# A change to a kernel

A Trainium2 kernel in raw Bass. Each change is traced through the code before it is run; then its result is given, and at the end why.

## The inputs

From the reference program:

~~~python
D_MODEL = 1024
BATCH = 1
SEQ = 256
DEPTH = 2
HEAD_DIM = 64
ATTN_WIDTH = D_MODEL // 2
N_Q_HEADS = ATTN_WIDTH // HEAD_DIM
N_KV_HEADS = 2
GQA_GROUP = N_Q_HEADS // N_KV_HEADS
KV_WIDTH = N_KV_HEADS * HEAD_DIM
WINDOW = 128
BLOCK = 128
N_BUCKETS = 32
MAX_DISTANCE = 128
SSM_GROUP_CH = 16
SSM_WIDTH = D_MODEL // 2
SSM_GROUPS = SSM_WIDTH // SSM_GROUP_CH
SSM_STATE = 64
DT_MIN = 1e-3
DT_MAX = 1e-1
N_BRANCHES = 2
IN_COLS = ATTN_WIDTH + 2 * KV_WIDTH + SSM_WIDTH + N_BRANCHES * D_MODEL
D_FF = 2816
N_EXPERTS = 8
TOP_K = 2
D_FF_EXPERT = 3584
N_DENSE = (DEPTH + 1) // 2
N_MOE = DEPTH // 2
PLE_DIM = 256
DEEPNORM_ALPHA = (2 * DEPTH) ** 0.25
DEEPNORM_BETA = (8 * DEPTH) ** -0.25
LN_EPS = 1e-5
NEG_INF = -1e30
kernel_name = "hybrid_swa_s5_moe_deepnorm"
~~~

The reference program's inputs, by name, type and shape:

~~~text
x: float32 [1, 256, 1024]
p: float32 [2, 1, 256, 256]
rel_bias: float32 [32, 8]
w_in: float32 [2, 1024, 3328]
attn_sinks: float32 [2, 8]
ssm_lambda_re: float32 [2, 32, 64]
ssm_lambda_im: float32 [2, 32, 64]
ssm_log_dt: float32 [2, 32]
ssm_b_re: float32 [2, 32, 64, 16]
ssm_b_im: float32 [2, 32, 64, 16]
ssm_c_re: float32 [2, 32, 16, 64]
ssm_c_im: float32 [2, 32, 16, 64]
ssm_d: float32 [2, 512]
w_glu: float32 [2, 512, 512]
b_glu: float32 [2, 512]
w_branch_attn: float32 [2, 512, 1024]
w_branch_ssm: float32 [2, 512, 1024]
w_out: float32 [2, 1024, 1024]
ln1_g: float32 [2, 1024]
ln1_b: float32 [2, 1024]
ffn_w_gate_up: float32 [1, 1024, 5632]
ffn_w_down: float32 [1, 2816, 1024]
moe_router: float32 [1, 1024, 8]
moe_w_gate_up: float32 [1, 8, 1024, 7168]
moe_w_down: float32 [1, 8, 3584, 1024]
ple_w_proj: float32 [2, 256, 1024]
ple_w_gate: float32 [2, 1024, 1024]
ln2_g: float32 [2, 1024]
ln2_b: float32 [2, 1024]
~~~

## The kernel

This version passes the check below. Parts that the changes do not touch are left out, as marked.

~~~python
from contextlib import ExitStack
import numpy as np
import concourse.bass as bass
from concourse import mybir
F32 = mybir.dt.float32
F32R = mybir.dt.float32r
I32 = mybir.dt.int32
U32 = mybir.dt.uint32
ALU = mybir.AluOpType
ACT = mybir.ActivationFunctionType
AX = mybir.AxisListType.X
P = 128
D = 1024
SEQ = 256
DEPTH = 2
KD = D // P
NB = SEQ // P
HEADS, HD, BUCKETS = 8, 64, 32
AW = 512
KA = AW // P
SG, SCH, SST = 32, 16, 64
CL = 4
NC = SEQ // CL
ST = SG * SST // P
DFF, DFE, NE, PLE = 2816, 3584, 8, 256
# ... lines 26 to 31 left out
FSTEPS = DFF // 256
ESTEPS = DFE // 512
PLAIN_UNITS = 22
DENSE_UNITS = 27
FFN_UNITS = 3 * FSTEPS
# ... lines 37 to 63 left out
def program(nc, x, xT_in, pT_in, relb, hot_in, const_in, sinks, lre_in, lim_in, ldt_in, bc_in,
# ... lines 65 to 67 left out
    with ctx:
        BASE, END = 16512, 229344
        top = [0]
        def place(name, shape, dt=F32, at=None):
# ... lines 72 to 77 left out
        def sem(name):
            return ctx.enter_context(nc.semaphore(name))
# ... lines 80 to 84 left out
        small = place("small", [P, 48, 32])
        pT = place("pT", [P, 2, SEQ])
        xT_at = top[0]
        xT = place("xT", [P, KD, SEQ])
# ... lines 89 to 99 left out
        def overlay(name, shape, dt=F32):
# ... lines 101 to 130 left out
        ident, iota = cst[:, 0:P], cst[:, P:2 * P]
# ... lines 132 to 144 left out
        gth = cut(16 * SEQ, 16, reset=0)
        qT = cut(4 * SEQ, 4)
        kT = cut(2 * SEQ, 2)
# ... lines 148 to 153 left out
        vw = cut(4 * 512, 4)
        cpow = cut(2 * ST * CL * 32, 2).rearrange("p r (a t c) -> p r a t c", a=ST, t=CL)
# ... lines 156 to 158 left out
        gin = cut(ST * 2 * P, ST, 2)
        shifted = cut(ST * SEQ, ST)
        turns = cut(2 * ST * NC, 2, ST)
        assert at[0] == RAW_AT
        raw = cut(4 * ST * SCH, 4, ST)
        assert at[0] <= ARENA // 8 * 8
        bpow = cut(2 * ST * P, 2, reset=prod_at).rearrange("p r (a k c) -> p r a k c", a=ST, k=CL)
        c0 = cut(2 * ST * 32, 2, ST, reset=pr_at)
        aT = cut(4 * SEQ, 4, reset=gin_at)
# ... lines 168 to 173 stand in the diff
        mtmp = vw[:, 2, :].rearrange("p (a b) -> p a b", a=2)
        rows = cut(HEADS * BIAS_W, HEADS, reset=0)
        relb_sb = cut(HEADS * P, HEADS)
        assert at[0] <= 16 * SEQ and BIAS_W <= ST * 32
# ... lines 178 to 181 left out
        PWR, PWI = 16, 24
# ... lines 183 to 197 left out
        bank = [psum[:, i, :] for i in range(8)]
        def halves(b):
            return bank[b][:, :].rearrange("p (a b) -> p a b", a=2)
        OUT_BANKS = (2, 3, 5, 6)
# ... lines 202 to 210 left out
        powers_ready, bias_banks = sem("powers_ready"), (7, 6, 5, 4)
        bias_ps, bias_row, bias_out = sem("bias_row_ready"), sem("bias_row_copied"), sem("bias_row_stored")
# ... lines 213 to 219 stand in the diff
        g_full = sem("gemm_group_full")
        g_free = [sem("gemm_bank0_free"), sem("gemm_bank1_free")]
        u_ready, bu_full, bu_free = sem("u_ready"), sem("bu_full"), sem("bu_free")
# ... lines 223 to 225 left out
        qk_ready = sem("qkv_ready")
# ... lines 227 to 242 left out
        def arrived(eng, u):
            eng.wait_ge(landed[u % RING], 16 * (u // RING + 1))
# ... lines 245 to 256 left out
        def split_used(eng, u, laps=0):
            eng.wait_ge(halves_used, split_index(u) + 1 + laps)
        def plain_used(eng, u):
            l, i = divmod(u, DENSE_UNITS + FFN_UNITS)
            if i < 18:
                eng.wait_ge(g_full, l * GEMM_GROUPS + PLAIN_GROUPS[i])
            elif i < PLAIN_UNITS - 1:
                eng.wait_ge(out_used, 3 * l + i - 17)
            else:
                eng.wait_ge(o_full, 3 * l + 2)
        def make_hi(eng, u, laps=0):
            n = split_index(u)
            eng.wait_ge(landed[u % RING], 16 * (u // RING + 1) + laps * 16)
            if n >= SPLIT:
                eng.wait_ge(halves_used, n - SPLIT + 1 + laps * RING)
            eng.activation(wh[:, u % SPLIT, :], ring[:, u % RING, :], ACT.Copy).then_inc(hi_ready, 1)
        def make_lo(eng, u, laps=0):
            eng.wait_ge(hi_ready, split_index(u) + 1 + laps * RING)
            eng.tensor_tensor(wl[:, u % SPLIT, :], ring[:, u % RING, :], wh[:, u % SPLIT, :].bitcast(F32),
                              ALU.subtract).then_inc(lo_ready, 1)
        class Chain:
            def __init__(self, eng, s):
                self.eng, self.sem, self.n, self.base = eng, s, 0, 0
            def link(self, ins):
# ... lines 281 to 286 stand in the diff
            for q in quarters:
                for k in range(CL):
                    ins = copy(dst[32 * k:32 * k + 32, 2 * g:2 * g + 2, q, :, k:CL], src[32 * q:32 * q + 32, 2 * g:2 * g + 2, :, 0:CL - k])
            ins.then_inc(done, 1)
        def dense_units(l):
# ... lines 292 to 295 left out
            wi = w_in[l]
# ... lines 297 to 306 left out
        def _(sp):
            for row, src in ((LDT, ldt_in), (LIM, lim_in), (LRE, lre_in)):
                sp.dma_start(small[:, row, :], src).then_inc(angle_dma, 16)
            sp.dma_start(xT[:], xT_in.rearrange("(k p) n -> p k n", p=P)).then_inc(xT_dma, 16)
# ... lines 311 to 322 left out
            def small_loads():
                sp.dma_start(raw.rearrange("p a b c -> p (a b c)"), bc_in[0]).then_inc(raw_dma, 16)
                sp.dma_start(cst[:], const_in[:, :]).then_inc(const_dma, 16)
                for dst, src in ((sm_d, d_in), (sm_hb, bglu_in), (sink, sinks)):
                    sp.dma_start(dst, src).then_inc(prep_in, 16)
# ... lines 328 to 334 left out
            for l in range(DEPTH):
                if l:
                    split_used(sp, PLAIN_UNITS)
                    sp.dma_start(raw.rearrange("p a b c -> p (a b c)"), bc_in[l]).then_inc(raw_dma, 16)
# ... lines 339 to 402 left out
        def _(pe):
# ... lines 404 to 431 left out
            for l in range(DEPTH):
                U, G = l * (DENSE_UNITS + FFN_UNITS), l * GEMM_GROUPS
# ... lines 434 to 436 left out
                def project(kind):
                    u, g = state["u"], state["g"]
# ... lines 439 to 449 stand in the diff
                        b = open_group(g + 1)
                        for t in range(NB):
                            for k in range(KD):
                                mm = pe.matmul(b[:, t * P:(t + 1) * P], xT[:, k, t * P:(t + 1) * P], w[:, k, P:2 * P],
                                               start=(k == 0), stop=(k == KD - 1))
                        mm.then_inc(g_full, 1)
                        state["g"] += 1
                    state["u"] += 1
                def turn_maps():
# ... lines 459 to 462 left out
                    for n in range(8):
                        if n >= 4:
                            pe.wait_ge(gin_ready, 8 * l + n - 3)
                        b = bank[4 + n % 4]
                        for t in range(2):
                            for ri in range(2):
# ... lines 469 to 481 stand in the diff
                    pe.wait_ge(gin_ready, 8 * (l + 1))
                    for s in shifted_ready:
                        pe.wait_ge(s, n + 1)
                    if b:
                        pe.wait_ge(bu_free, n)
                    for i in range(8):
                        u4 = shifted[:, 8 * b + i].rearrange("p (m t) -> p m t", t=CL)
                        for ri in range(2):
                            mm = pe.matmul(bank[2 + ri][:, i * NC:(i + 1) * NC], gin[:, 8 * b + i, ri, :], u4[:, :, CL - 1],
                                           start=True, stop=True)
# ... lines 492 to 498 stand in the diff
                    x = xs[b].rearrange("p r (i m) -> p r i m", m=NC)
                    for cc in range(2):
                        for q in range(4):
                            i = 4 * cc + q
                            pe.matmul(y[32 * q:32 * q + 32, cc * SEQ:(cc + 1) * SEQ], local[:, 8 * b + i], shifted[:, 8 * b + i],
                                      start=True, stop=False, skip_group_check=True)
                        for t in range(CL):
                            for ri in range(2):
                                for q in range(4):
                                    i = 4 * cc + q
                                    mm = pe.matmul(y5[32 * q:32 * q + 32, cc, 1:NC, t], cpow[:, ri, 8 * b + i, t], x[:, ri, i, 0:NC - 1],
                                                   start=False, stop=(t == CL - 1 and ri == 1), skip_group_check=True)
                    mm.then_inc(y_full, 1)
                def scores(i):
                    n, kv = i // 2, i % 2
                    if i == 0:
                        pe.wait_ge(qk_ready, 4 * (l + 1))
                    if 4 * l + i >= 1:
                        pe.wait_ge(pt_ready, 4 * l + i)
                    keys = SEQ if n else P
                    for j in range(4):
                        h = 4 * kv + j
                        q = HD * (h % 2)
                        mm = pe.matmul(halves(5 + j % 2)[:, j // 2, SEQ - keys:SEQ], qT[q:q + HD, h // 2, n * P:(n + 1) * P],
                                       kT[q:q + HD, kv, 0:keys], start=True, stop=True)
                    mm.then_inc(sc_full, 1)
                def transpose_probs(i):
                    n = i // 2
                    if i == 0:
                        pe.wait_ge(const_dma, 16)
                    pe.wait_ge(probs, 4 * l + i + 1)
                    for j in range(4):
                        for s in range(1 - n, 2):
                            mm = pe.transpose(bank[5 + j // 2][:, (2 * (j % 2) + s) * P:(2 * (j % 2) + s + 1) * P],
                                              lg[:, j, s * P:(s + 1) * P], ident)
                    mm.then_inc(pt_full, 1)
                def attend(i):
                    n, kv = i // 2, i % 2
                    pe.wait_ge(pt_ready, 4 * l + i + 1)
                    if 4 * l + i >= 1:
                        pe.wait_ge(a_ready, 4 * l + i)
                    for j in range(4):
                        blocks = range(1 - n, 2)
                        for s in blocks:
                            mm = pe.matmul(bank[7][HD * (j % 2):HD * (j % 2) + HD, (j // 2) * P:(j // 2 + 1) * P],
                                           vt[:, s - 1 + n, kv * HD:(kv + 1) * HD], pr[:, 2 * j + s, :],
                                           start=(s == blocks[0]), stop=(s == 1))
                    mm.then_inc(av_full, 1)
                project("u")
                if l == 0:
                    bias_rows(0)
                project("u")
# ... lines 551 to 569 stand in the diff
                transpose_probs(2)
                project("g")
                attend(2), scores(3)
# ... lines 573 to 628 left out
                pe.wait_ge(m_ready, KD * (l + 1))
# ... lines 630 to 649 left out
                if l == 1:
                    pe.wait_ge(rt_lo, 1)
                    pe.wait_ge(pp_read, 3)
                    dst = bank[0][0:NE, 0:SEQ]
# ... lines 654 to 731 left out
            def project(j, o, u, it):
                for kk in (0, 4):
                    pe.wait_ge(lo_ready, split_index(u) + 1 + it * EXPERT_UNITS)
                    for k in range(4):
                        mm = product(bank[HIDDEN_BANKS[j % 2][o]], xgh[:, kk + k, :], xgl[:, kk + k, :], u, 4, k, 0, 512,
                                     kk + k == 0, kk + k == KD - 1)
                    mm.then_inc(halves_used, 1)
                    u += 1
# ... lines 740 to 803 left out
        def _(act):
# ... lines 805 to 807 left out
            def copy_rows(turn):
                for n, b in enumerate(bias_banks):
                    h = 4 * turn + n
                    act.wait_ge(bias_ps, h + 1)
                    act.activation(rows[:, h, :], bank[b][:, 0:BIAS_W], ACT.Copy).then_inc(bias_row, 1)
            for l in range(DEPTH):
                G = l * GEMM_GROUPS
                gate = [0]
                def group(g):
                    act.wait_ge(g_full, G + g + 1)
                    return halves(g % 2)
                def gates():
                    g = 6 + gate[0] if gate[0] < 7 else 15
                    act.activation(gth[:, 2 * gate[0]:2 * gate[0] + 2, :], group(g), ACT.Tanh, scale=0.5).then_inc(g_free[g % 2], 1)
                    gate[0] += 1
                def exp_probs(i):
                    act.wait_ge(soft_in, 2 * (4 * l + i + 1))
                    act.activation(esk, esk, ACT.Exp).then_inc(soft_exp, 1)
                    for j in range(4):
                        part = lg[:, j, (1 - i // 2) * P:]
                        ins = act.activation(part, part, ACT.Exp, bias=neg_mx[:, j:j + 1], accum_out=den[:, j:j + 1])
                    ins.then_inc(soft_exp, 1)
                def copy_probs(i):
                    act.wait_ge(pt_full, 4 * l + i + 1)
                    if 4 * l + i >= 1:
                        act.wait_ge(av_full, 4 * l + i)
                    n = i // 2
                    for j in range(2):
                        src = bank[5 + j][:, :].rearrange("p (h s n) -> p h s n", h=2, s=2)
                        dst = pr[:, 4 * j:4 * j + 4, :].rearrange("p (h s) n -> p h s n", h=2)
                        ins = act.activation(dst[:, :, 1 - n:, :], src[:, :, 1 - n:, :], ACT.Copy)
                    ins.then_inc(pt_ready, 1)
                def copy_attended(i):
                    n, kv = i // 2, i % 2
                    act.wait_ge(av_full, 4 * l + i + 1)
                    src = bank[7][:, 0:2 * P].rearrange("p (c n) -> p c n", c=2)
                    act.activation(aT[:, 2 * kv:2 * kv + 2, n * P:(n + 1) * P], src, ACT.Copy).then_inc(a_ready, 1)
                for g in (0, 1):
                    act.activation(uT[:, 2 * g:2 * g + 2, :], group(g), ACT.Copy).then_inc(u_ready, 1)
                    act.wait_ge(u_ready, 2 * l + g + 1)
# ... lines 848 to 882 stand in the diff
                    g = 13 + m // 2
                    act.wait_ge(g_full, G + g + 1)
                    ins = act.activation(uT[:, m, :], bank[g % 2][:, (m % 2) * SEQ:(m % 2 + 1) * SEQ], ACT.Tanh,
                                         bias=sm_hb[:, 4 * l + m:4 * l + m + 1], scale=0.5)
                    ins.then_inc(glu_th, 1)
                    if m % 2:
                        act.wait_ge(glu_th, 4 * l + m + 1)
                        act.nop().then_inc(g_free[g % 2], 1)
                copy_probs(3), gates(), copy_attended(3)
                U = l * (DENSE_UNITS + FFN_UNITS) + PLAIN_UNITS
                act.wait_ge(m_ready, KD * (l + 1))
                act.wait_ge(pt_dma, 16 * (l + 1))
                act.activation(pTh[:], pT[:], ACT.Copy).then_inc(pT_hi, 1)
                make_hi(act, U), make_hi(act, U + 1)
                def turned(b):
                    for q in range(2):
                        act.wait_ge(t_full, 4 * l + 2 * b + q + 1)
                        src = bank[OUT_BANKS[2 * b + q]][:, :].rearrange("p (k n) -> p k n", k=4)
                        act.activation(xTh[:, 4 * q:4 * q + 4, b * P:(b + 1) * P], src, ACT.Copy).then_inc(xT_hi, 1)
                def copy_projection(b):
                    split_used(act, U)
                    act.wait_ge(ln_ready, 2 * NB * l + b + 1)
                    for o in range(2):
                        ins = act.activation(xa[:, b, o * 512:(o + 1) * 512], bank[(0, 1, 4, 7)[2 * b + o]][:, :], ACT.Copy, scale=0.5)
                    ins.then_inc(pp_read, 1)
                make_hi(act, U + 2)
                turned(0)
                if l == 1:
                    act.wait_ge(rt_dma, 16)
                    act.activation(rth[:], rt, ACT.Copy).then_inc(rt_hi, 1)
# ... lines 913 to 922 left out
                for b in (1, 0):
                    for o in (2 * b, 2 * b + 1):
                        ins = act.activation(pth[:, o, :], bank[OUT_BANKS[o]][:, :], ACT.Tanh, scale=0.5)
                    ins.then_inc(pg_th, 1)
                if l == 0:
# ... lines 928 to 932 left out
                    def hidden_hi(i, par):
# ... lines 934 to 936 left out
                        act.activation(hidh[:, par, :], hff[:], ACT.Copy).then_inc(hid_hi, 1)
                    V = U + 7
# ... lines 939 to 943 left out
                    with act.Fori(1, FSTEPS // 2) as m:
                        laps = m - 1
                        for t in range(2):
                            make_hi(act, V + 3 * t, laps)
                            hidden_tanh(2 * m + 1 + t, t)
                            make_hi(act, V + 3 * t + 1, laps)
                            hidden_hi(2 * m + 1 + t, t)
                            make_hi(act, V + 3 * t + 2, laps)
# ... lines 952 to 957 stand in the diff
                        b, q = i // 2, i % 2
                        src = bank[g % 2][:, :].rearrange("p (k n) -> p k n", k=4)
                        act.activation(xT[:, 4 * q:4 * q + 4, b * P:(b + 1) * P], src, ACT.Copy).then_inc(xT_ready, 1)
                        act.wait_ge(xT_ready, i + 1)
                        act.nop().then_inc(g_free[g % 2], 1)
# ... lines 963 to 965 left out
            def copy_gathered(x0, n0, it):
                for half in range(2):
# ... lines 968 to 972 left out
                    act.activation(xgh[:, 4 * half:4 * half + 4, :], b[:, :].rearrange("p (a b) -> p a b", a=4),
                                   ACT.Copy).then_inc(xg_ready, 1)
# ... lines 975 to 981 left out
            def hidden_hi(i, x, it):
                act.activation(hidh[:, i % 2, :], slot_group(x, it)[:, :], ACT.Copy).then_inc(hT_ready, 1)
            def expert(it, last):
# ... lines 985 to 988 left out
                act.activation(spread[:], slot_group(1, it)[:, 0:2 * P].rearrange("p (a b) -> p a b", a=2),
                               ACT.Copy).then_inc(spread_ready, 1)
                act.wait_ge(spread_ready, it + 1)
                act.nop().then_inc(x_free[1], 1)
# ... lines 993 to 1012 left out
                act.activation(ye[:, 512:1024], bank[3][:, :], ACT.Copy).then_inc(ye_ready, 1)
# ... lines 1014 to 1027 left out
        def _(pool):
# ... lines 1029 to 1032 left out
                    pool.wait_ge(ln_used, 2 * n)
                pool.dma_start(lnp[:], ln_in[n]).then_inc(ln_dma, 16)
# ... lines 1035 to 1088 stand in the diff
                    pool.dma_start(rt, router.rearrange("(k p) n -> p k n", p=P)).then_inc(rt_dma, 16)
                    root(2)
# ... lines 1091 to 1094 left out
        def _(dve):
# ... lines 1096 to 1132 left out
            dve.nop().then_inc(powers_ready, 1)
# ... lines 1134 to 1148 left out
            scratch_a, scratch_b = xb[:, 1, :], lg.rearrange("p a b -> p (a b)")
            def powers(l, n):
                wide = [P, ST, n, SCH]
                return (small[:, r:r + n, l * ST:(l + 1) * ST].rearrange("p k a -> p a k").unsqueeze(3).to_broadcast(wide)
# ... lines 1153 to 1159 stand in the diff
                t1, t2 = (t[:, 0:ST * n * SCH].rearrange("p (a k c) -> p a k c", a=ST, k=n) for t in (scratch_a, scratch_b))
                for rows_, cols_ in halves_of:
                    for ri in range(2):
                        dve.tensor_copy(bpow[rows_, ri, :, 0, cols_], raw[rows_, ri])
                dve.tensor_tensor(t1, br, lr, ALU.mult)
                link(dve.tensor_tensor(t2, bi, li, ALU.mult))
                for rows_, cols_ in halves_of:
                    link(dve.tensor_tensor(bpow[rows_, 0, :, 1:, cols_], t1[rows_], t2[rows_], ALU.subtract))
                dve.tensor_tensor(t1, br, li, ALU.mult)
                link(dve.tensor_tensor(t2, bi, lr, ALU.mult))
                for rows_, cols_ in halves_of:
# ... lines 1171 to 1177 stand in the diff
                dve.tensor_tensor(t[0], raw[:, 2], kr, ALU.mult)
                dve.tensor_tensor(t[1], raw[:, 3], ki, ALU.mult)
                dve.tensor_tensor(t[2], raw[:, 2], ki, ALU.mult)
# ... lines 1181 to 1190 stand in the diff
                dve.tensor_tensor(t1, cr, lr, ALU.mult)
                link(dve.tensor_tensor(t2, ci, li, ALU.mult))
                for rows_, cols_ in halves_of:
                    link(dve.tensor_tensor(cpow[rows_, 0, :, :, cols_], t1[rows_], t2[rows_], ALU.subtract))
                dve.tensor_tensor(t1, cr, li, ALU.mult)
                link(dve.tensor_tensor(t2, ci, lr, ALU.mult))
                for rows_, cols_ in halves_of:
# ... lines 1198 to 1204 stand in the diff
            link(dve.tensor_tensor(sm(NI), sm(RR), sm(SN), ALU.mult))
            link(dve.tensor_tensor(sm(DEN), sm(LRE), sm(LRE), ALU.mult))
# ... lines 1207 to 1218 left out
            dve.tensor_scalar(sm_hb, sm_hb, 0.5, None, ALU.mult).then_inc(params_ready, 1)
            def layer_norm(n, src, dst, b):
# ... lines 1221 to 1229 left out
                dve.tensor_tensor(dst[:, b, :], dst[:, b, :], lnp[:, 1, :], ALU.add).then_inc(ln_ready, 1)
                dve.wait_ge(ln_ready, NB * n + b + 1)
                dve.nop().then_inc(ln_used, 1)
            def add_input(l, blocks):
# ... lines 1234 to 1240 left out
                if 0 in blocks:
                    dve.nop().then_inc(res_ready, 1)
            def first_picks():
                for b in range(NB):
                    dve.tensor_scalar(pick[:, b, :], iota, posm[:, b, 0:1], None, ALU.is_equal)
                    ins = dve.tensor_scalar(pickw[:, b, :], iota, posm[:, b, 0:1], comb[:, b, 0:1], ALU.is_equal, ALU.mult)
                ins.then_inc(pick_ready, 1)
            def route():
# ... lines 1249 to 1256 left out
                dve.tensor_tensor(gts[:, 0:2], top[:, :, 1], top[:, :, 0], ALU.subtract).then_inc(soft_in, 1)
# ... lines 1258 to 1269 left out
                dve.nop().then_inc(sel_ready, 1)
            def assign_slots():
# ... lines 1272 to 1279 left out
                dve.nop().then_inc(routed, 1)
                dve.tensor_copy(npass[0:1, 0:1], cnt[0:1, 0:1]).then_inc(pass_ready, 1)
                dve.wait_ge(pass_ready, 1)
            for l in range(DEPTH):
# ... lines 1284 to 1295 stand in the diff
                    dve.tensor_tensor(prod[:, 0, :], re, co, ALU.mult)
                    dve.tensor_tensor(prod[:, 1, :], im, si, ALU.mult)
                    dve.tensor_tensor(prod[:, 2, :], im, co, ALU.mult)
                    dve.tensor_tensor(prod[:, 3, :], re, si, ALU.mult).then_inc(bu_free, 1)
# ... lines 1300 to 1302 left out
                    for i in range(8):
                        a = l * ST + 8 * b + i
                        for ri in range(2):
                            ins = dve.tensor_tensor_scan(vw[:, 2 + ri, i * NC:(i + 1) * NC], small[:, RHO, a:a + 1].to_broadcast([P, NC]),
                                                         vw[:, ri, i * NC:(i + 1) * NC], 0.0, ALU.mult, ALU.add)
                    link(ins)
                    dve.tensor_tensor(prod[:, 0, :], vw[:, 2, :], co, ALU.mult)
                    dve.tensor_tensor(prod[:, 1, :], vw[:, 3, :], si, ALU.mult)
                    dve.tensor_tensor(prod[:, 2, :], vw[:, 2, :], si, ALU.mult)
                    link(dve.tensor_tensor(prod[:, 3, :], vw[:, 3, :], co, ALU.mult))
# ... lines 1313 to 1318 stand in the diff
                    dve.wait_ge(sc_full, 4 * l + i + 1)
                    if l == 0 and i == 0:
                        dve.wait_ge(bias_dma, 16)
                    if 4 * l + i >= 1:
                        dve.wait_ge(pt_full, 4 * l + i)
                    for j in range(2):
                        h = 4 * kv + j
                        ins = dve.tensor_tensor(lg[:, j:4:2, o:], halves(5 + j)[:, :, o:], bias[:, h:h + 3:2, o:], ALU.add)
                    link(ins)
                    link(dve.tensor_reduce(mx, lg[:, :, o:], AX, ALU.max))
                    sk = sink[:, 8 * l + 4 * kv:8 * l + 4 * kv + 4]
                    link(dve.tensor_tensor(mx, mx, sk, ALU.max))
                    dve.tensor_tensor(esk, sk, mx, ALU.subtract).then_inc(soft_in, 1)
                    dve.tensor_scalar(neg_mx, mx, -1.0, None, ALU.mult).then_inc(soft_in, 1)
                def normalise(i):
                    o = (1 - i // 2) * P
                    dve.wait_ge(soft_exp, 2 * (4 * l + i + 1))
                    link(dve.tensor_tensor(den, den, esk, ALU.add))
                    link(dve.reciprocal(den, den))
                    dve.tensor_tensor(lg[:, :, o:], lg[:, :, o:], den.unsqueeze(2).to_broadcast([P, 4, SEQ - o]),
                                      ALU.mult).then_inc(probs, 1)
                def skip_terms(b):
                    dve.wait_ge(y_full, 2 * l + b + 1)
                    for cc in range(2):
                        ch = 2 * b + cc
# ... lines 1344 to 1359 stand in the diff
                for k in range(KD):
                    g = 16 + k
                    dve.wait_ge(g_full, G + g + 1)
                    a = bank[g % 2]
                    link(dve.scalar_tensor_tensor(out=mtmp[:, 0, :], in0=gth[:, k, :], scalar=1.0, in1=a[:, 0:SEQ],
# ... lines 1365 to 1367 left out
                    dve.nop().then_inc(g_free[g % 2], 1)
                    dve.tensor_tensor(mT[:, k, :], mtmp[:, 0, :], mtmp[:, 1, :], ALU.add).then_inc(m_ready, 1)
                    dve.wait_ge(m_ready, KD * l + k + 1)
                if l == 0:
                    dve.wait_ge(x_dma, 16)
                link(dve.tensor_scalar(xa[:], xa[:], ALPHA, None, ALU.mult))
# ... lines 1374 to 1379 stand in the diff
                    for o in range(2):
                        part = xa[:, b, o * 512:(o + 1) * 512]
# ... lines 1382 to 1384 left out
                    if b == 0:
                        make_lo(dve, U + 2)
                        if l == 1:
                            dve.wait_ge(rt_hi, 1)
                            dve.tensor_tensor(rtl[:], rt, rth[:].bitcast(F32), ALU.subtract).then_inc(rt_lo, 1)
                for i in range(4):
# ... lines 1391 to 1393 left out
                    dve.tensor_tensor(xTl[part], bank[OUT_BANKS[i]][:, :].rearrange("p (k n) -> p k n", k=4), xTh[part].bitcast(F32),
                                      ALU.subtract).then_inc(xT_lo, 1)
# ... lines 1396 to 1399 left out
                else:
# ... lines 1401 to 1406 left out
                    for s in x_free:
                        dve.nop().then_inc(s, 1)
                    dve.wait_ge(pg_th, 4)
                    dve.nop().then_inc(outer_added, 1)
# ... lines 1411 to 1416 left out
                def hidden_lo(i, par):
                    dve.wait_ge(hid_hi, i)
                    dve.tensor_tensor(hidl[:, par, :], hff[:], hidh[:, par, :].bitcast(F32), ALU.subtract).then_inc(h_ready, 1)
                    dve.wait_ge(h_ready, i)
                if l == 0:
                    V = U + 7
# ... lines 1423 to 1449 left out
            def picks(n):
                for b in range(NB):
                    slot = posm[:, b, bass.ds(n, 1)]
                    dve.tensor_scalar(pick[:, b, :], iota, slot, None, ALU.is_equal)
                    ins = dve.tensor_scalar(pickw[:, b, :], iota, slot, comb[:, b, bass.ds(n, 1)], ALU.is_equal, ALU.mult)
                ins.then_inc(pick_ready, 1)
            def gathered_lo(x0, n, it):
                for half in range(2):
                    dve.wait_ge(xg_ready, n + half + 1)
                    x = x0 + half
                    dve.tensor_tensor(xgl[:, 4 * half:4 * half + 4, :], bank[5 + x % 2][:, :].rearrange("p (a b) -> p a b", a=4),
                                      xgh[:, 4 * half:4 * half + 4, :].bitcast(F32), ALU.subtract).then_inc(xg_lo, 1)
                    dve.wait_ge(xg_lo, n + half + 1)
                    dve.nop().then_inc(x_free[x % 2], 1)
# ... lines 1464 to 1469 left out
            def hidden_lo(i, x, it):
                dve.wait_ge(hT_ready, it * ESTEPS + i + 1)
                dve.tensor_tensor(hidl[:, i % 2, :], bank[5 + x % 2][:, :], hidh[:, i % 2, :].bitcast(F32),
                                  ALU.subtract).then_inc(hT_lo, 1)
# ... lines 1474 to 1570 left out
~~~

## The check

Each version is built for the chip and then run in the instruction-level simulator with its race detector on. The run must end, and the outputs must be finite and agree with the reference within bounds. A version can fail by a data race, a semaphore race, a deadlock, NaN or inf, wrong values, a read of memory that it has not written, or a refusal by the build. The simulator fills memory that was never written with NaN and refuses most reads of bytes that still belong to an earlier tile.

## Change 1, to the kernel above

~~~diff
--- before.py
+++ after.py
@@ -168,6 +168,7 @@
         yT = cut(4 * SEQ, 4)
         mT = cut(KD * SEQ, KD)
         assert at[0] == gin_at + ST * 2 * P
+        ltmp = gth[:, 14:16, :].rearrange("p a b -> p (a b)")
         uT = xb[:, 0, :].rearrange("p (c n) -> p c n", c=4)
         xs = (xb[:, 1, :].rearrange("p (r n) -> p r n", r=2), vw[:, 0:2, :])
         ga, sT = (prod[:, 2 * i:2 * i + 2, :].rearrange("p a (t n) -> p (a t) n", t=2) for i in range(2))
@@ -213,7 +214,8 @@
         pt_dma, ln_dma, rt_dma, out_dma = sem("ple_input_landed"), sem("ln_landed"), sem("router_landed"), sem("out_stored")
         dve_step, pool_step, final_step = sem("vector_step"), sem("pool_step"), sem("vector_final_step")
         exp_in, exp_out = sem("prep_for_scalar"), sem("prep_from_scalar")
-        params_ready, turns_ready, raw_dma, zeroed = sem("params_ready"), sem("turns_ready"), sem("state_maps_landed"), sem("zeroed")
+        turns_used = sem("turns_used")
+        params_ready, turns_ready, raw_dma, zeroed = sem("params_ready"), sem("turns_ready"), sem("state_maps_landed"), [sem("zeroed_by_pool"), sem("zeroed_by_scalar")]
         bpow_ready, cpow_ready = sem("input_powers_ready"), sem("output_powers_ready")
         gin_full, gin_ready = sem("input_maps_turned"), sem("input_maps_ready")
         local_full, local_ready, shifted_ready = sem("local_maps_full"), sem("local_maps_ready"), [sem("shifted_by_scalar"), sem("shifted_by_pool")]
@@ -281,6 +283,25 @@
                 ins.then_inc(self.sem, 1)
                 self.n += 1
                 self.eng.wait_ge(self.sem, self.base + self.n)
+        def make_turns(eng, link, temps, l):
+            co, si = turns[:, 0], turns[:, 1]
+            eng.memset(co[:, :, 0:1], 1.0)
+            link(eng.memset(si[:, :, 0:1], 0.0))
+            for j in range(6):
+                k = 1 << j
+                n = min(ST, 256 // k)
+                for a in range(0, ST, n):
+                    s0 = l * ST + a
+                    wr = small[:, PWR + 2 + j, s0:s0 + n].unsqueeze(2).to_broadcast([P, n, k])
+                    wi = small[:, PWI + 2 + j, s0:s0 + n].unsqueeze(2).to_broadcast([P, n, k])
+                    t1, t2 = (t[:, 0:n * k].rearrange("p (a b) -> p a b", a=n) for t in temps)
+                    c_in, c_out, s_in, s_out = co[:, a:a + n, 0:k], co[:, a:a + n, k:2 * k], si[:, a:a + n, 0:k], si[:, a:a + n, k:2 * k]
+                    eng.tensor_tensor(c_out, c_in, wr, ALU.mult)
+                    eng.tensor_tensor(t1, s_in, wi, ALU.mult)
+                    eng.tensor_tensor(s_out, s_in, wr, ALU.mult)
+                    link(eng.tensor_tensor(t2, c_in, wi, ALU.mult))
+                    eng.tensor_tensor(c_out, c_out, t1, ALU.subtract)
+                    link(eng.tensor_tensor(s_out, s_out, t2, ALU.add))
         def shift_inputs(copy, g, quarters, done):
             src = uT.rearrange("p c (m t) -> p c m t", t=CL)
             dst = shifted.rearrange("p (c q) (m t) -> p c q m t", q=4, t=CL)
@@ -439,11 +460,10 @@
                     w = slot(u, KD)
                     arrived(pe, u)
                     b = open_group(g)
-                    for t in range(2):
-                        for q, m in ((0, HD), (HD, HD)) if kind == "kv" else ((0, P),):
-                            for k in range(KD):
-                                mm = pe.matmul(b[q:q + m, t * SEQ:(t + 1) * SEQ], w[:, k, t * m:(t + 1) * m], xT[:, k, :],
-                                               start=(k == 0), stop=(k == KD - 1))
+                    for t in range(1 if kind == "kv" else 2):
+                        for k in range(KD):
+                            mm = pe.matmul(b[:, t * SEQ:(t + 1) * SEQ], w[:, k, t * P:(t + 1) * P], xT[:, k, :],
+                                           start=(k == 0), stop=(k == KD - 1))
                     mm.then_inc(g_full, 1)
                     state["g"] += 1
                     if kind == "kv":
@@ -469,13 +489,20 @@
                                 mm = pe.transpose(b[:, (2 * t + ri) * P:(2 * t + ri + 1) * P],
                                                   bpow[:, ri, 2 * n + t].rearrange("p k c -> p (k c)"), ident)
                         mm.then_inc(gin_full, 1)
-                def local_maps():
-                    pe.wait_ge(cpow_ready, l + 1)
+                def local_products():
+                    pe.wait_ge(cpow_ready, 2 * l + 1)
                     pe.wait_ge(gin_ready, 8 * (l + 1))
-                    for i in range(ST):
+                    for c in range(4):
                         for ri in range(2):
-                            mm = pe.matmul(bank[7][:, i * 32:(i + 1) * 32], bpow[:, ri, i].rearrange("p k c -> p (k c)"), c0[:, ri, i],
-                                           start=(ri == 0), stop=(ri == 1))
+                            for q in range(4):
+                                mm = pe.matmul(bank[7][32 * q:32 * q + 32, c * P:(c + 1) * P], c0[:, ri, 4 * c + q],
+                                               bpow[:, ri, 4 * c + q].rearrange("p k c -> p (k c)"),
+                                               start=(ri == 0), stop=(ri == 1), skip_group_check=True)
+                    mm.then_inc(local_full, 1)
+                def turn_local():
+                    pe.wait_ge(local_ready, 2 * l + 1)
+                    for c in range(4):
+                        mm = pe.transpose(bank[7][:, c * P:(c + 1) * P], ltmp[:, c * P:(c + 1) * P], ident)
                     mm.then_inc(local_full, 1)
                 def input_states(b):
                     n = 2 * l + b
@@ -492,7 +519,8 @@
                     mm.then_inc(bu_full, 1)
                 def output_states(b):
                     n = 2 * l + b
-                    pe.wait_ge(local_ready, l + 1)
+                    pe.wait_ge(local_ready, 2 * (l + 1))
+                    pe.wait_ge(cpow_ready, 2 * (l + 1))
                     pe.wait_ge(xs_ready, n + 1)
                     y = bank[4 if b == 0 else 2]
                     y5 = y[:, :].rearrange("p (c m t) -> p c m t", c=2, t=CL)
@@ -551,19 +579,18 @@
                 if l == 0:
                     bias_rows(1)
                 project("q")
+                project("q")
                 turn_maps()
-                project("q")
-                input_states(0)
                 project("kv")
-                local_maps(), input_states(1), scores(0)
+                local_products(), input_states(0), scores(0)
                 project("g")
-                output_states(0)
+                turn_local(), input_states(1)
                 project("g")
-                transpose_probs(0), output_states(1)
+                transpose_probs(0)
                 project("g")
-                attend(0), scores(1)
+                attend(0), scores(1), output_states(0)
                 project("g")
-                transpose_probs(1)
+                transpose_probs(1), output_states(1)
                 project("g")
                 attend(1), scores(2)
                 project("g")
@@ -848,35 +875,38 @@
                     act.nop().then_inc(g_free[g], 1)
                     if l == 0:
                         copy_rows(g)
-                        act.wait_ge(zeroed, 3)
+                        act.wait_ge(zeroed[0], 3)
                     shift_inputs(lambda d, s: act.activation(d, s, ACT.Copy), g, (0, 1, 2), shifted_ready[0])
                 for g in (2, 3):
                     src = group(g)
                     act.activation(qT[:, 2 * (g - 2):2 * (g - 1), :], src, ACT.Copy, scale=HD ** -0.5).then_inc(qk_ready, 1)
                     act.wait_ge(qk_ready, 4 * l + g - 1)
                     act.nop().then_inc(g_free[g % 2], 1)
-                    if g == 2:
-                        for n in range(8):
-                            act.wait_ge(gin_full, 8 * l + n + 1)
-                            dst = gin[:, 2 * n:2 * n + 2].rearrange("p a r n -> p (a r n)")
-                            act.activation(dst, bank[4 + n % 4][:, :], ACT.Copy).then_inc(gin_ready, 1)
-                act.activation(kT, group(4), ACT.Copy).then_inc(qk_ready, 1)
+                for n in range(8):
+                    act.wait_ge(gin_full, 8 * l + n + 1)
+                    dst = gin[:, 2 * n:2 * n + 2].rearrange("p a r n -> p (a r n)")
+                    act.activation(dst, bank[4 + n % 4][:, :], ACT.Copy).then_inc(gin_ready, 1)
+                for kv in range(2):
+                    for q in (0, HD):
+                        ins = act.activation(kT[q:q + HD, kv, :], group(4)[kv * HD:(kv + 1) * HD, 0, :], ACT.Copy)
+                ins.then_inc(qk_ready, 1)
                 act.wait_ge(qk_ready, 4 * l + 3)
                 act.nop().then_inc(g_free[0], 1)
                 act.wait_ge(g_full, G + 6)
                 act.activation(vt, bank[1][:, 0:2 * P].rearrange("p (a b) -> p a b", a=2), ACT.Copy).then_inc(qk_ready, 1)
                 act.wait_ge(qk_ready, 4 * l + 4)
                 act.nop().then_inc(g_free[1], 1)
-                act.wait_ge(local_full, l + 1)
+                act.wait_ge(local_full, 2 * l + 1)
+                act.activation(ltmp, bank[7][:, :], ACT.Copy).then_inc(local_ready, 1)
+                act.wait_ge(local_full, 2 * l + 2)
                 act.activation(local.rearrange("p a c -> p (a c)"), bank[7][:, :], ACT.Copy).then_inc(local_ready, 1)
                 if l == 0:
                     act.wait_ge(bias_out, 16)
-                gates()
-                exp_probs(0), gates(), copy_probs(0), gates()
+                gates(), exp_probs(0), gates(), copy_probs(0), gates(), copy_attended(0)
+                exp_probs(1), gates(), copy_probs(1), gates()
                 act.wait_ge(gelu_in, l + 1)
                 act.activation(ga, ga, ACT.Tanh, scale=GELU_C).then_inc(gelu_th, 1)
-                copy_attended(0)
-                exp_probs(1), gates(), copy_probs(1), gates(), copy_attended(1)
+                copy_attended(1)
                 exp_probs(2), gates(), copy_probs(2), gates(), copy_attended(2)
                 exp_probs(3)
                 for m in range(4):
@@ -952,6 +982,11 @@
                     V += 6 * (FSTEPS // 2 - 1)
                     hidden_tanh(FSTEPS, 0), hidden_hi(FSTEPS, 0), make_hi(act, V)
                     assert V + 1 == DENSE_UNITS + FFN_UNITS
+                    split_used(act, V)
+                    for v in (bpow.rearrange("p r a k c -> p (r a k c)"), c0.rearrange("p r a c -> p (r a c)"),
+                              cpow.rearrange("p r a t c -> p (r a t c)")):
+                        ins = act.activation(v, iota[:, 0:1].to_broadcast([P, v.shape[1]]), ACT.Copy)
+                    ins.then_inc(zeroed[1], 1)
                     for i in range(4):
                         g = 24 + i
                         act.wait_ge(g_full, g + 1)
@@ -1035,54 +1070,33 @@
             def zero(*views):
                 for v in views:
                     ins = pool.memset(v, 0.0)
-                ins.then_inc(zeroed, 1)
+                ins.then_inc(zeroed[0], 1)
             def zero_maps():
                 zero(bpow.rearrange("p r a k c -> p (r a k c)"))
                 zero(cpow.rearrange("p r a t c -> p (r a t c)"), c0.rearrange("p r a c -> p (r a c)"))
-            def make_turns(l):
-                link = c.link
-                co, si = turns[:, 0], turns[:, 1]
-                pool.memset(co[:, :, 0:1], 1.0)
-                link(pool.memset(si[:, :, 0:1], 0.0))
-                for j in range(6):
-                    k = 1 << j
-                    n = min(ST, 256 // k)
-                    for a in range(0, ST, n):
-                        s0 = l * ST + a
-                        wr = small[:, PWR + 2 + j, s0:s0 + n].unsqueeze(2).to_broadcast([P, n, k])
-                        wi = small[:, PWI + 2 + j, s0:s0 + n].unsqueeze(2).to_broadcast([P, n, k])
-                        t1, t2 = (pT[:, i, 0:n * k].rearrange("p (a b) -> p a b", a=n) for i in range(2))
-                        c0_, c1_, s0_, s1_ = co[:, a:a + n, 0:k], co[:, a:a + n, k:2 * k], si[:, a:a + n, 0:k], si[:, a:a + n, k:2 * k]
-                        pool.tensor_tensor(c1_, c0_, wr, ALU.mult)
-                        pool.tensor_tensor(t1, s0_, wi, ALU.mult)
-                        pool.tensor_tensor(s1_, s0_, wr, ALU.mult)
-                        link(pool.tensor_tensor(t2, c0_, wi, ALU.mult))
-                        pool.tensor_tensor(c1_, c1_, t1, ALU.subtract)
-                        link(pool.tensor_tensor(s1_, s1_, t2, ALU.add))
-                pool.nop().then_inc(turns_ready, 1)
             def root(n):
                 for b in range(NB):
                     pool.wait_ge(var_ready, NB * n + b + 1)
                     pool.tensor_tensor(rstd, veps, half_neg, ALU.pow).then_inc(rstd_ready, 1)
             zero_maps()
             zero(shifted.rearrange("p a n -> p (a n)"))
-            pool.wait_ge(powers_ready, 1)
-            make_turns(0)
+            pool.wait_ge(zeroed[0], 3)
             pool.dma_start(pT[:], pT_in[0].rearrange("(k p) n -> p k n", p=P)).then_inc(pt_dma, 16)
             load_ln(0)
             for l in range(DEPTH):
                 for g in range(2):
                     pool.wait_ge(u_ready, 2 * l + g + 1)
                     shift_inputs(pool.tensor_copy, g, (3,), shifted_ready[1])
+                if l == 0:
+                    pool.wait_ge(turns_used, 1)
+                    make_turns(pool, c.link, (vw[:, 3, 0:256], vw[:, 3, 256:512]), 1)
+                    pool.nop().then_inc(turns_ready, 1)
                 pool.wait_ge(pT_lo, l + 1)
                 if l == 0:
                     root(0)
                     load_ln(1)
-                    make_turns(1)
                     split_used(pool, PLAIN_UNITS)
                     pool.dma_start(pT[:], pT_in[1].rearrange("(k p) n -> p k n", p=P)).then_inc(pt_dma, 16)
-                    split_used(pool, DENSE_UNITS + FFN_UNITS - 1)
-                    zero_maps()
                     root(1)
                     load_ln(2)
                 else:
@@ -1153,7 +1167,7 @@
                         for r in (LAR, LAI))
             def input_powers(l):
                 dve.wait_ge(raw_dma, 16 * (l + 1))
-                dve.wait_ge(zeroed, 3 * l + 1)
+                dve.wait_ge(zeroed[l], 1)
                 n = CL - 1
                 lr, li = powers(l, n)
                 br, bi = (raw[:, i].unsqueeze(2).to_broadcast([P, ST, n, SCH]) for i in range(2))
@@ -1171,7 +1185,7 @@
                     ins = dve.tensor_tensor(bpow[rows_, 1, :, 1:, cols_], t1[rows_], t2[rows_], ALU.add)
                 ins.then_inc(bpow_ready, 1)
                 dve.wait_ge(bpow_ready, l + 1)
-            def output_powers(l):
+            def output_maps(l):
                 wide = [P, ST, SCH]
                 kr, ki = (small[:, r, l * ST:(l + 1) * ST].unsqueeze(2).to_broadcast(wide) for r in (CRE, CIM))
                 t = [v[:, n:n + ST * SCH].rearrange("p (a c) -> p a c", a=ST) for v in (scratch_a, scratch_b) for n in (0, 256)]
@@ -1181,10 +1195,12 @@
                 link(dve.tensor_tensor(t[3], raw[:, 3], kr, ALU.mult))
                 dve.tensor_tensor(raw[:, 0], t[0], t[1], ALU.subtract)
                 link(dve.tensor_tensor(raw[:, 1], t[2], t[3], ALU.add))
-                dve.wait_ge(zeroed, 3 * l + 2)
+                dve.wait_ge(zeroed[l], 2 - l)
                 for rows_, cols_ in halves_of:
                     dve.tensor_copy(c0[rows_, 0, :, cols_], raw[rows_, 0])
-                    dve.tensor_scalar(c0[rows_, 1, :, cols_], raw[rows_, 1], -1.0, None, ALU.mult)
+                    ins = dve.tensor_scalar(c0[rows_, 1, :, cols_], raw[rows_, 1], -1.0, None, ALU.mult)
+                ins.then_inc(cpow_ready, 1)
+            def output_powers(l):
                 lr, li = powers(l, CL)
                 cr, ci = (raw[:, i].unsqueeze(2).to_broadcast([P, ST, CL, SCH]) for i in range(2))
                 t1, t2 = (v.rearrange("p (a k c) -> p a k c", a=ST, k=CL) for v in (scratch_a, scratch_b))
@@ -1198,7 +1214,7 @@
                     ins = dve.scalar_tensor_tensor(out=cpow[rows_, 1, :, :, cols_], in0=t1[rows_], scalar=-1.0, in1=t2[rows_],
                                                    op0=ALU.mult, op1=ALU.subtract)
                 ins.then_inc(cpow_ready, 1)
-                dve.wait_ge(cpow_ready, l + 1)
+                dve.wait_ge(cpow_ready, 2 * (l + 1))
             input_powers(0)
             link(dve.tensor_tensor(sm(NR), sm(RR), sm(CS), ALU.mult))
             link(dve.tensor_scalar(sm(NR), sm(NR), -1.0, None, ALU.add))
@@ -1284,12 +1300,15 @@
                 G = l * GEMM_GROUPS
                 if l:
                     input_powers(l)
-                output_powers(l)
+                output_maps(l)
+                if l == 0:
+                    make_turns(dve, link, (scratch_a[:, 0:256], scratch_b[:, 0:256]), 0)
                 def scan_states(b):
                     n = 2 * l + b
                     if b == 0:
-                        dve.wait_ge(turns_ready, l + 1)
-                        dve.wait_ge(local_full, l + 1)
+                        if l:
+                            dve.wait_ge(turns_ready, l)
+                        dve.wait_ge(local_full, 2 * l + 1)
                     co, si = (turns[:, i, 8 * b:8 * b + 8, :].rearrange("p a m -> p (a m)") for i in range(2))
                     re, im = bank[2][:, :], bank[3][:, :]
                     dve.wait_ge(bu_full, n + 1)
@@ -1313,6 +1332,8 @@
                     dve.tensor_tensor(xs[b][:, 0, :], prod[:, 0, :], prod[:, 1, :], ALU.subtract)
                     dve.tensor_tensor(xs[b][:, 1, :], prod[:, 2, :], prod[:, 3, :], ALU.add).then_inc(xs_ready, 1)
                     dve.wait_ge(xs_ready, n + 1)
+                    if n == 1:
+                        dve.nop().then_inc(turns_used, 1)
                 def logits(i):
                     n, kv = i // 2, i % 2
                     o = (1 - n) * P
@@ -1344,16 +1365,18 @@
                         ins = dve.scalar_tensor_tensor(out=yT[:, ch, :], in0=uT[:, ch, :], scalar=sm_d[:, 4 * l + ch:4 * l + ch + 1],
                                                        in1=bank[4 if b == 0 else 2][:, cc * SEQ:(cc + 1) * SEQ], op0=ALU.mult, op1=ALU.add)
                     link(ins)
-                scan_states(0), scan_states(1), logits(0), skip_terms(0), normalise(0), skip_terms(1)
+                output_powers(l)
+                scan_states(0), logits(0), scan_states(1), normalise(0), logits(1), skip_terms(0), normalise(1), skip_terms(1)
                 link(dve.tensor_tensor(ga, yT, yT, ALU.mult))
                 link(dve.tensor_scalar(ga, ga, 0.044715, 1.0, ALU.mult, ALU.add))
                 dve.tensor_tensor(ga, ga, yT, ALU.mult).then_inc(gelu_in, 1)
+                logits(2)
                 dve.wait_ge(gelu_th, l + 1)
                 link(dve.scalar_tensor_tensor(out=ga, in0=ga, scalar=1.0, in1=yT, op0=ALU.add, op1=ALU.mult))
                 dve.tensor_scalar(ga, ga, 0.5, None, ALU.mult).then_inc(gelu_ready, 1)
+                normalise(2)
                 dve.wait_ge(gelu_ready, l + 1)
                 link(dve.tensor_scalar(yT, ga, 0.5, None, ALU.mult))
-                logits(1), normalise(1), logits(2), normalise(2)
                 logits(3), normalise(3)
                 dve.wait_ge(glu_th, 4 * (l + 1))
                 dve.scalar_tensor_tensor(out=sT, in0=uT, scalar=1.0, in1=yT, op0=ALU.add, op1=ALU.mult).then_inc(s_ready, 1)
@@ -1374,6 +1397,8 @@
                 U = l * (DENSE_UNITS + FFN_UNITS) + PLAIN_UNITS
                 dve.wait_ge(pT_hi, l + 1)
                 dve.tensor_tensor(pTl[:], pT[:], pTh[:].bitcast(F32), ALU.subtract).then_inc(pT_lo, 1)
+                if l == 0:
+                    dve.wait_ge(turns_ready, 1)
                 make_lo(dve, U), make_lo(dve, U + 1)
                 for b in range(NB):
                     dve.wait_ge(o_full, (NB + 1) * l + b + 1)
~~~

### Trace

1. Hunks in order.
- `ltmp` names `gth[:, 14:16, :]`.
- `turns_used` is new, and `zeroed` becomes a pair of semaphores.
- `make_turns` becomes shared by DVE and Pool, with a `temps` argument.
- PE: the K projection is one 128-row matmul group. `local_products` and `turn_local` replace `local_maps` in bank 7. The waits of `output_states` change, and so does the layer order.
- ACT: gin copies come after both q groups, kT takes four copies, there are two local copies, softmax is reordered, and three Copy writes zero the maps for layer 1.
- Pool: turns for layer 1 come after `turns_used`, with temps in `vw[:, 3]`. The second `zero_maps` is removed.
- DVE: `output_maps` is split from `output_powers`, the turns for layer 0 are made here, the scan/softmax order changes, and a `turns_ready` wait precedes `make_lo`.

2. `ltmp`: does it hit live bytes? `gth` starts at arena element 0, so `ltmp` covers 3584 to 4095. In layer 0 `rows` and `relb_sb` share the elements of `gth`. The assert `at[0] <= 16 * SEQ` with `relb_sb` of 8*128 = 1024 bounds 8*BIAS_W to 3072, so `rows`, which a DMA may still be storing, ends below 3584. `relb_sb` may overlap, but `copy_rows(0)` and `copy_rows(1)` wait `bias_ps` up to 8 before ACT reaches `ltmp`, so the PE reads are done. The eighth gate, which owns rows 14:16, runs after `copy_probs(3)`; by then the PE transposes that read `ltmp` have completed through `local_full`. In layer 1 ACT has passed the `m_ready` wait of layer 0. Closed.

3. Values in `local_products`. The old form gave bpow^T c0 for map i at columns 32i. The new matmul has lhsT c0 [128, 32] and rhs bpow [128, 128], giving c0^T bpow at partitions 32q, columns 128c, i = 4c+q. The transpose of chunk c puts its columns at 128c+32q = 32i. For c=0, q=0, i=0; c=1, q=2, i=6 at column 192; c=3, q=3, i=15 at 480. These match.

4. Accumulation flags. By the Trainium skill's PSUM page, a start clears bits over the bank and the written quadrant only. For each c, the ri=0 starts touch quadrants 0 to 3, then ri=1 adds to each. Chunk c+1 clears bits after chunk c has finished, and data stays. No sum is lost.

5. Bank 7 order. `local_products` waits `gin_ready` 8(l+1), so turn_maps copies are out. `turn_local` waits `local_ready` 2l+1, raised by the ACT copy to `ltmp`. ACT waits `local_full` 2l+2 before copying `local`. `attend(0)` waits `pt_ready`, which ACT raises after that copy. Closed.

6. K projection. For kv, `range(1)` writes 128 rows: head 0 at partitions 0 to 63, head 1 at 64 to 127. ACT copies `group(4)[kv*HD:(kv+1)*HD, 0, :]` to both halves of `kT[:, kv]`, the duplication formerly done by PE. Starts are 0 and 64; `shift_inputs` already moves partitions on ACT. One `qk_ready` increment remains, so 4(l+1) still holds.

7. `cpow_ready` now rises twice per layer. `local_products` needs 2l+1 (c0 written), `output_states` needs 2l+2, and DVE waits 2(l+1). `local_ready` is 2 per layer likewise. Counts agree for l=0 (1, 2) and l=1 (3, 4). Does `prod` overwrite bpow while PE reads it? `scan_states(0)` waits `local_full` 2l+1, raised after the products. Closed.

8. Layer-0 turns on DVE. Temps are `scratch_a[:, 0:256]` and `scratch_b[:, 0:256]`. The last reads of `t` in `output_maps` end in a link, and `make_turns` ends in a link before `output_powers` reuses them. j=0: n=16, k=1; j=5: n=8, k=32, two trips of 256 elements, reaching turn column 63. Fits.

9. Deadlock by hand, layer 0. PE runs q, q, turn_maps (n=4 waits gin_ready 1); ACT copies both q groups, then gin: satisfied. PE kv, products, `input_states(0)`, `scores(0)` need ACT's vt only. Group 6 needs g_free from group 4, given. `turn_local` needs the `ltmp` copy; `input_states(1)` needs `bu_free` 1 from scan 0. DVE logits(0) has `sc_full` 1, then scan 1 has `bu_full` 2, then normalise(0) has ACT `exp_probs(0)`. PE transposes 0, group 8, attend 0, scores 1, output 0; ACT supplies copy_probs(0) after gate 7.

10. Middle and end. DVE logits(1), skip_terms(0) (`y_full` 1), normalise(1) (`soft_exp` 4), skip_terms(1). PE transposes 1, output 1, group 10. ACT waits `gelu_in` after gate 10, and DVE reaches it with `y_full` 2. DVE logits(2) needs scores(2), which PE issues after attend(1); its `a_ready` 1 came from the earlier `copy_attended(0)`. exp 2 follows `copy_attended(1)`. normalise(2) then logits(3) proceed. Gates are still seven before the last. No cycle.

11. Reused softmax and attention buffers: logits(i) waits `pt_full` before overwriting `lg`. `aT` and `yT` lie on `gin`, and both first writers follow `input_states(1)` through `av_full` 1 and `y_full` 1.

12. Zeroing on ACT. Old Pool waited `split_used` for DENSE_UNITS+FFN_UNITS-1; the new assert makes V that same unit. `zeroed[1]` gets one increment, and DVE waits 1 and `2 - l` = 1. Pool's three increments are on `zeroed[0]` alone. The source is `iota[:, 0:1]`; its constants are ordered behind PE's use of ident. That column must hold 0: the host constant is not printed, but slots are matched against it as an index, so 0 is natural.

13. Pool's `make_turns(1)`: `turns_used` follows DVE's wait for `xs_ready` 2, so turns(0) and `vw[:, 3]` are fully read. `xs[1]` is `vw[:, 0:2]` and `mtmp` is `vw[:, 2]`; neither meets row 3. `turns` itself was written during the FFN phase in the passing version, so FFN tiles do not share it. `vw[:, 3]` may lie beneath an FFN tile. DVE waits `turns_ready` before `make_lo`, but ACT's `make_hi(act, U)` and `pTh` write have no such wait. Which overlays cover row 3 is in left-out lines, so this remains open without printed evidence of a clash.

14. Moving pT's first load: pT is no longer scratch, so nothing writes it before the DMA. The layer-1 load still waits `pT_lo` and `split_used`.

15. Weighing: no printed line yields a failure. The riskiest new access is Pool's temps in `vw[:, 3]`, closed for DVE by `dve.wait_ge(turns_ready, 1)`; the remaining doubt is ACT's early split tiles, which would show as a data race. The forecast is a pass.

Verdict before the run: it passes the check (chance of passing: 74 in 100).

### Result

The version passed the check. It also gave the right result on a Trainium2 chip.

## Why change 1 passed

A near version failed with a data race:

~~~text
RaceCondition: Single-core race (core 0)
WRITE(arena_63) without proper synchronization with prior op WRITE(arena_63) which is Pool instruction #9, but this WRITE is only synchronized with Pool instructions through #5.
Prior Instruction I-6087 :  PL Memset out=[dt.float32@arena_63_set+20736:[[27912, 128], [1, 4096]]] mode=Const constant=0  update:S[zeroed_by_pool]++1
Current Instruction I-6091 :  PL TensorCopy wait:S[u_ready]>=1 out=[dt.float32@arena_63_set+21504:[[27912, 32], [1024, 2], [1, 256]]] in=[dt.float32@xb_51_set+196608:[[2048, 32], [1, 512]]] 
~~~

From that version to this one:

~~~diff
--- before.py
+++ after.py
@@ -1081,4 +1081,5 @@
             zero_maps()
             zero(shifted.rearrange("p a n -> p (a n)"))
+            pool.wait_ge(zeroed[0], 3)
             pool.dma_start(pT[:], pT_in[0].rearrange("(k p) n -> p k n", p=P)).then_inc(pt_dma, 16)
             load_ln(0)
~~~

The fragile place is the Pool start-up. The old Pool order was `zero(shifted...)`, then `make_turns(0)`, whose `link` calls each waited on a semaphore raised by a later Pool instruction. The change deletes that call, so those waits go with it. What follows on Pool is `shift_inputs(pool.tensor_copy, g, (3,), shifted_ready[1])`, which writes into `shifted` just after its memset. The `u_ready` wait does not help: ACT raises it before its own wait on `zeroed[0]`.

The added `pool.wait_ge(zeroed[0], 3)` restores the order. `zero_maps()` gives two increments and `zero(shifted...)` the third.

The near version lacks only that line. Its message names the Memset of [1, 4096] and a TensorCopy starting 768 elements into the same tensor, 32 partitions wide, synchronized with Pool only "through #5" while the memset is #9.

The rule is the message's: a Pool write needs synchronization with an earlier Pool write to the same bytes. The Trainium skill's GPSIMD page adds that consecutive Pool instructions do not order the Q7 cores. The named copy (k = 0) starts at partition 0, so its cores are the memset's own. Copies for k = 1 to 3 start at 32, 64 and 96, so cores 0 and 1 write partitions that other cores zeroed; a late zero there is a real hazard, not run on a chip.

The trace in hindsight. The forecast was right, but no step tests the line that the near version lacks. Step 14 covers the place and discusses only `pT`, passing over the removed `make_turns(0)` waits and the added `zeroed[0]` wait. Step 15 accordingly names the wrong riskiest access.

Step 9 is false: "need ACT's vt only". `local_products` also waits for `cpow_ready` 1, which DVE raises, `input_states(0)` also waits for `gin_ready` 8 and for both `shifted_ready` semaphores, one raised by Pool, and `scores(0)` needs all four `qk_ready` increments.

Step 12 calls the assert on `V` new, but the diff prints it as an unchanged line; that `V` is the old unit still holds. Steps 12 and 13 rested on left-out lines: that column 0 of `iota` holds 0, and which overlays cover `vw[:, 3]`. The simulator run and the right chip result speak for the zero column. The run reported no race for ACT's `make_hi(act, U)`.

To carry over. When a change deletes a block between a Pool memset and a later Pool write to the same tensor, check whether that block's semaphore waits were what ordered the two, and find the explicit wait that replaces them.
